# A change to a kernel

A Trainium2 kernel in raw Bass. Each change is traced through the code before it is run; then its result is given, and at the end why.

## The inputs

From the reference program:

~~~python
D_MODEL = 1024
BATCH = 1
SEQ = 256
DEPTH = 2
DEC_BATCH = 1
DEC_SEQ = 32
PAST_LEN = 256
CHUNK = 64
N_EVEN = (DEPTH + 1) // 2
N_ODD = DEPTH // 2
NORM_EPS = 1e-6
CONV_W = 4
DA = 512
NB_A = 8
DBLK_A = DA // NB_A
LRU_C = 8.0
HB = 8
DHB = 64
DB = HB * DHB
N_PREV_CHUNKS = 8
BAND_PAST = N_PREV_CHUNKS * CHUNK
MAX_REL = 128
HC = 8
DK = 128
DV = 128
DCK = HC * DK
DCV = HC * DV
N_QKV = 2 * DCK + DCV
DELTA_CHUNK = 64
N_EXPERTS = 64
TOP_K = 8
N_GROUPS = 8
TOPK_GROUPS = 4
D_EXPERT = 256
D_SHARED = 256
ROUTE_SCALE = 2.5
IN0 = 2 * DA + 3 * DB
IN1 = N_QKV + DCV + 2 * HC
kernel_name = 'hybrid_streaming_encoder_step'
~~~

The reference program's inputs, by name, type and shape:

~~~text
x_prompt: float32 [1, 256, 1024]
x_sample: float32 [1, 32, 1024]
c_prompt: float32 [1, 1024]
c_sample: float32 [1, 1024]
cache_b_k: float32 [1, 1, 256, 8, 64]
cache_b_v: float32 [1, 1, 256, 8, 64]
state_a_conv: float32 [1, 1, 3, 512]
state_a_h: float32 [1, 1, 512]
state_c_conv: float32 [1, 1, 3, 3072]
state_c_S: float32 [1, 1, 8, 128, 128]
norm1_g: float32 [2, 1024]
norm2_g: float32 [2, 1024]
final_g: float32 [1024]
w_mod: float32 [2, 1024, 6144]
b_mod: float32 [2, 6144]
w_in0: float32 [1, 1024, 2560]
w_out0: float32 [1, 1024, 1024]
a_conv_w: float32 [1, 4, 512]
a_conv_b: float32 [1, 512]
a_w_r: float32 [1, 8, 64, 64]
a_b_r: float32 [1, 512]
a_w_i: float32 [1, 8, 64, 64]
a_b_i: float32 [1, 512]
a_lambda: float32 [1, 512]
b_rel_bias: float32 [1, 8, 257]
w_in1: float32 [1, 1024, 4112]
w_out1: float32 [1, 1024, 1024]
c_conv_w: float32 [1, 4, 3072]
c_A_log: float32 [1, 8]
c_dt_bias: float32 [1, 8]
c_norm_g: float32 [1, 128]
router_w: float32 [2, 1024, 64]
router_bias: float32 [2, 64]
e_w_gate: float32 [2, 64, 1024, 256]
e_w_up: float32 [2, 64, 1024, 256]
e_w_down: float32 [2, 64, 256, 1024]
s_w_gate: float32 [2, 1024, 256]
s_w_up: float32 [2, 1024, 256]
s_w_down: float32 [2, 256, 1024]
~~~

## The kernel

This version passes the check below. Parts that the changes do not touch are left out, as marked.

~~~python
import numpy as np
import concourse.bass as bass
# ... lines 3 to 8 stand in the diff
D, NP_, NS, T = 1024, 256, 32, 288
KC = D // 128
GROUPS = [(0, NP_), (NP_, T)]
TILES = [(0, 128), (128, 128), (256, 32)]
CH, EPS = 64, 1e-6
HB, DHB, HC = 8, 64, 8
NE, EG, TOPK, DE = 64, 8, 8, 256
CAP = 96
LIM = 4096
XPAD = NP_ + NS + 6
SEG = NP_ + 3
XW = XPAD - 3
# ... lines 21 to 29 stand in the diff
    at, out = 0, {}
    for name, w in widths.items():
        out[name] = (at, at + w)
        at += w
    return out, at
CST, CST_N = places(CST_W)
# ... lines 36 to 59 left out
def build(nc, t):
    sem = {n: nc.alloc_semaphore(n) for n in SEMS}
# ... lines 62 to 68 left out
    cst = sb("cst", [128, CST_N])
# ... lines 70 to 72 left out
    ycat = sb("ycat", [128, KC, T])
# ... lines 74 to 81 left out
    ps = [nc.alloc_psum_tensor(f"ps{b}", [128, 512], F32) for b in range(8)]
    def C(name, p=128):
        return cst[0:p, CST[name][0]:CST[name][1]]
# ... lines 85 to 98 left out
    ident, ones = C("ident"), C("ones")
    place = [0]
    cv = carver(place)
# ... lines 102 to 113 left out
    cv = carver(place)
    qf, kf, vf, zf = (cv(HC, T) for _ in range(4))
    kdec = cv(3, HC, 128)
    share = cv(1, 5400)[:, 0, :]
    uu = share[:, 0:3072].rearrange("p (t h v) -> p t h v", t=3, h=HC)
# ... lines 119 to 122 left out
    lbuf = cv(2, 512)
    SQ0 = place[0]
    nbuf, xbuf, dbuf, ybuf, ubuf, kbe, vbe, egb = (cv(2, 512) for _ in range(8))
    sqb = arena[:, SQ0:SQ0 + 16 * T].rearrange("p (c x) -> p c x", c=16)
    kdcol = cv(3, 8)
    gtm, btm, spt, gcol, glast, begc = (cv(3, 8) for _ in range(6))
    spw = cv(6, 24)
    sdec = cv(5, HC)
    def att(t):
        P = TILES[t][1]
        return atm[:, t * 1024:t * 1024 + HC * P].rearrange("p (h i) -> p h i", h=HC)
    def four(buf, P):
        return buf[:, 0:4 * P].rearrange("p (h i) -> p h i", h=4)
    place = [0]
    cv = carver(place)
    ysh = cv(3, D)
# ... lines 139 to 151 stand in the diff
    rowi = cv(3, 8).bitcast(I32)
    idx = cv(NE, 3).bitcast(I32)
    icg = cv(2, 1).bitcast(I32)
# ... lines 155 to 160 stand in the diff
            self.eng, self.own, self.n = eng, own, {}
        def go(self, ins, name=None):
            name = name or self.own
            self.n[name] = self.n.get(name, 0) + 1
            ins.then_inc(sem[name], 1)
            self.last = name
        def __call__(self, ins, name=None):
# ... lines 168 to 173 left out
    with nc.Block() as block:
        @block.sync
        def _(sp):
# ... lines 177 to 223 left out
            def moe_loads(l):
# ... lines 225 to 243 left out
                with sp.If(more > 0):
                    sp.wait_ge(sem["dn"], NE * (l + 1))
                    with sp.Fori(0, 2) as bb:
                        with sp.Fori(0, NE) as e:
                            sp.wait_ge(sem[f"od{l}"], bb * NE + e + 1)
                            for n in range(3):
                                sp.dma_start(ring[:, n, :], at(w, e, 3, W0 + n)).then_inc(sem[f"ow{l}"], 16)
                    sp.wait_ge(sem[f"od{l}"], 2 * NE + 1)
# ... lines 252 to 263 left out
        def _(pe):
# ... lines 265 to 327 left out
            def scores(n):
                j, hd = units[n]
# ... lines 330 to 369 left out
            def moe(l):
# ... lines 371 to 409 left out
                pe.wait_ge(sem["mask"], l + 1)
# ... lines 411 to 415 left out
                for jj, (t0, PP) in enumerate(TILES):
                    last = mm(ps[7][:, 192:256], ones[0:PP, :], msk[0:PP, jj, :], start=(jj == 0), stop=(jj == 2))
                last.then_inc(sem["rank_ps"], 1)
                def slot_tables(sel_name, ps_name, base):
                    for g in range(8):
# ... lines 421 to 428 stand in the diff
                pe.wait_ge(sem["shd_sb"], 3 * (l + 1))
                def take(e, p):
                    pe.wait_ge(sem[f"xg{p}"], e * 8 + (8 * (B - p) + 16))
                    for k in range(KC):
                        last = tr(ps[4 + k // 4][:, (k % 4) * CAP:(k % 4 + 1) * CAP],
# ... lines 434 to 444 left out
                def hidden(e):
                    pe.wait_ge(sem["hd"], e + (B + 1))
# ... lines 447 to 488 left out
                with pe.If(more > 0):
# ... lines 490 to 492 left out
                    with pe.Fori(0, 2) as bb:
                        for g in range(8):
# ... lines 495 to 502 stand in the diff
                            J = bb * NE + e
                            pe.wait_ge(s("og"), J * 16 + 16)
                            for k in range(KC):
                                last = tr(ps[4 + k // 4][:, (k % 4) * CAP:(k % 4 + 1) * CAP],
                                          xgb[0:CAP, 0, k * 128:(k + 1) * 128], ident[0:CAP, 0:CAP])
# ... lines 508 to 547 left out
            for j, (t0, P) in enumerate(TILES):
                mm(ps[6][0:P, 64 + j * 8:72 + j * 8], C("tri")[0:P, 0:P], gtm[0:P, j, :], start=True, stop=True)
                last = mm(ps[6][0:P, 96 + j * 8:104 + j * 8], C("same")[0:P, 0:P], gtm[0:P, j, :],
                          start=True, stop=True)
# ... lines 552 to 615 stand in the diff
            for n in range(10):
                c, g = n // 2, n % 2
# ... lines 618 to 625 left out
                for a in range(4):
                    hd = 4 * g + a
# ... lines 628 to 631 left out
                for a in range(4):
                    hd = 4 * g + a
                    mm(ob[:, a, :], st[:, hd, :], qf[:, hd, t0 + r0:t0 + r0 + R], start=True, stop=False)
                    last = mm(ob[:, a, :], uu[r0:r0 + R, j, hd, :], att(j)[r0:r0 + R, hd, r0:r0 + R],
                              start=False, stop=True)
                last.then_inc(sem["o_ps"], 1)
                for a in range(4):
                    hd = 4 * g + a
# ... lines 640 to 650 stand in the diff
            moe(1)
            sum_squares(4)
        @block.scalar
        def _(act):
            A = nc.scalar.activation
# ... lines 656 to 677 left out
            def mod_rows(l, b, bank):
# ... lines 679 to 681 left out
                A(modrow[0:2, b % 2, :], ps[bank][0:2, :], ACT.Copy).then_inc(sem["mod_row"], 1)
# ... lines 683 to 685 left out
            for i in range(16):
                act.wait_ge(sem["proj_ps"], i + 1)
                src, c = ps[i % 4], i % 4
                if i < 4:
                    (A(xpad[:, c, 3:3 + NP_], src[:, 0:NP_], ACT.Copy))
                    A(xpad[:, c, SEG + 3:SEG + 3 + NS], src[:, NP_:T], ACT.Copy).then_inc(sem["proj_ev"], 1)
                elif i < 8:
                    A(gaT[:, c, :], src[:, 0:T], ACT.Copy).then_inc(sem["proj_ev"], 1)
                elif i < 12:
                    A(qT[:, c, :], src[:, 0:T], ACT.Copy).then_inc(sem["proj_ev"], 1)
                else:
                    (A(ksT[:, c, NP_:T], src[:, NP_:T], ACT.Copy))
                    A(kT[:, c, :], src[:, 0:T], ACT.Copy).then_inc(sem["proj_ev"], 1)
# ... lines 699 to 713 left out
            for c in range(4):
                ins = A(tt_[:, c, :], rg[:, c, :], ACT.Tanh, scale=lamw[:, 7, c:c + 1])
# ... lines 716 to 719 left out
            for n in range(24):
                j, hd = n // 8, n % 8
# ... lines 722 to 730 left out
                for kt, K in kts:
                    ins = A(pT[0:K, n % 2, kt, 0:P], ps[2 + n % 2][0:K, kt * 128:kt * 128 + P], ACT.Copy)
                    if kt == kts[-1][0]:
                        ins.then_inc(sem["pt_sb"], 1)
# ... lines 735 to 740 left out
            def moe(l):
# ... lines 742 to 747 left out
                for j, (t0, P) in enumerate(TILES):
                    ins = A(lg[0:P, j, :], ps[6][0:P, j * 64:(j + 1) * 64], ACT.Copy)
                    L(ins, "act")
                L(A(score, lg, ACT.Sigmoid), "score")
                for j, (t0, P) in enumerate(TILES):
                    act.wait_ge(sem["tm_ps"], 3 * l + j + 1)
                    for hf in range(2):
                        ins = A(gb[0:P, j, hf * 512:(hf + 1) * 512], ps[2 * j + hf][0:P, :], ACT.Copy)
# ... lines 756 to 777 left out
                def rows(e, p, old):
# ... lines 779 to 781 left out
                    A(yb[0:CAP, p, 0:512], ps[0][0:CAP, :], ACT.Copy).then_inc(sem["ya_e"], 1)
                def step(e0, i=None):
# ... lines 784 to 787 left out
                    if e0:
                        act.wait_ge(sem["hd"], e + B)
# ... lines 790 to 803 left out
                with act.If(more > 0):
                    s = lambda n: sem[f"{n}{l}"]
                    with act.Fori(0, 2) as bb:
                        with act.Fori(0, NE) as e:
                            J = bb * NE + e
                            act.wait_ge(s("ovp"), J * 4 + 1)
                            for hf in range(2):
                                ins = A(xgT[:, 0, 4 * hf:4 * hf + 4, :],
                                        ps[4 + hf][:, 0:4 * CAP].rearrange("p (k s) -> p k s", k=4), ACT.Copy)
                            ins.then_inc(s("ova"), 1)
# ... lines 814 to 816 left out
                            A(hidT, ps[3][:, 0:2 * CAP].rearrange("p (a s) -> p a s", a=2), ACT.Copy).then_inc(s("ova"), 1)
                            act.wait_ge(s("ovp"), J * 4 + 4)
                            for hf in range(2):
                                ins = A(yb[0:CAP, 0, hf * 512:(hf + 1) * 512], ps[hf][0:CAP, :], ACT.Copy)
                            ins.then_inc(s("ova"), 1)
# ... lines 822 to 832 left out
            for i in range(32):
# ... lines 834 to 836 left out
                if i < 24:
# ... lines 838 to 840 left out
                    A(raw[:, n % 2, c, SEG + 3:SEG + 3 + NS], src[:, NP_:T], ACT.Copy).then_inc(sem["proj_ev"], 1)
# ... lines 842 to 846 left out
            L(A(spw[:, 1, :], spw[:, 0, :], ACT.Exp), "ab_act")
            for j, (t0, P) in enumerate(TILES):
                (A(btm[0:P, j, :], ps[6][0:P, j * 16 + 8:j * 16 + 16], ACT.Sigmoid))
            L(A(spw[:, 5, 0:8], M("alog"), ACT.Exp), "ab_act")
# ... lines 851 to 882 stand in the diff
                r0, R = (64 * (c % 2), 64) if c < 4 else (0, 32)
# ... lines 884 to 894 stand in the diff
        @block.vector
        def _(dve):
            V = nc.vector
            L = Chain(dve, "dve")
            def tt(o, a, b, op):
                return V.tensor_tensor(o, a, b, op)
            def ts(o, a, s1, s2, op0, op1=None):
                return V.tensor_scalar(o, a, s1, s2, op0, op1) if op1 is not None else V.tensor_scalar(o, a, s1, None, op0)
# ... lines 903 to 937 left out
            def apply_norm(k, l, which):
# ... lines 939 to 943 left out
                for c in range(KC):
                    for g, (a, b) in enumerate(GROUPS):
                        lastop = c == KC - 1 and g == 1
                        if l is None:
                            ins = ts(h[:, c, a:b], h[:, c, a:b], M("norms")[:, 32 + c:33 + c], None, ALU.mult)
                        else:
                            ins = ts(h[:, c, a:b], h[:, c, a:b], scale1[:, l, which, c, g:g + 1],
# ... lines 951 to 990 left out
            for n in range(24):
                j, hd = n // 8, n % 8
                t0, P = TILES[j]
                nk = (128, 256, T)[j]
                bias = (biasP0, biasP1, biasS)[j]
# ... lines 996 to 1012 left out
            def moe(l):
# ... lines 1014 to 1022 left out
                for j in range(3):
                    for g in range(8):
                        ins = V.max(top2[:, j, g, :], selv[:, j, g * 8:(g + 1) * 8])
# ... lines 1026 to 1044 left out
                                      imm_value=-3e30))
                L(tt(msk, tmp2, tmp1, ALU.is_lt), "mask")
                L(tt(gates, score, msk, ALU.mult))
# ... lines 1048 to 1056 stand in the diff
                L(ts(flagi[0:1, 0:1], cntf[0:1, 64:65], float(CAP), None, ALU.is_gt), "flag")
                L(V.memset(rk, 0.0))
                for j, (t0, P) in enumerate(TILES):
                    L(V.tensor_copy(rk[0:P, j, :], ps[7][0:P, j * 64:(j + 1) * 64]))
                L(V.tensor_tensor_scan(start, ones[:, 0:NE], cntf[:, 0:NE], 0.0, ALU.mult, ALU.add))
# ... lines 1062 to 1064 left out
                base_ = start.unsqueeze(1).broadcast_to([128, 3, NE])
                L(tt(tmp1, rk, base_, ALU.add))
                L(tt(tmp1, tmp1, msk, ALU.mult))
                for j in range(3):
                    L(V.max(rowif[:, j, :], tmp1[:, j, :]))
# ... lines 1070 to 1092 stand in the diff
                        chain(tt(f, f, shift, ALU.add))
                    return V.tensor_copy(ix[:, :, 2:3], f.unsqueeze(2))
                dve.wait_ge(sem["sel_ps"], 8 * l + 8)
                L(tables(L, None))
                def copy_gather(e, p, wait):
                    if wait:
# ... lines 1099 to 1101 left out
                def copy_scatter(e, p, wait):
                    if wait:
# ... lines 1104 to 1106 left out
                def take(e, p, wait):
                    dve.wait_ge(sem["trx"], e + (B + 1))
                    if wait:
# ... lines 1110 to 1112 left out
                def hidden_T(e, wait):
                    dve.wait_ge(sem["trh"], e + (B + 1))
                    if wait:
                        dve.wait_ge(sem["dn"], e + B)
                    V.tensor_copy(hidT, ps[3][:, 0:2 * CAP].rearrange("p (a s) -> p a s", a=2)).then_inc(sem["ht"], 1)
                def rows(e, p, wait):
                    copy_scatter(e, p, wait)
                    dve.wait_ge(sem["dn"], e + (B + 1))
                    V.tensor_copy(yb[0:CAP, p, 512:1024], ps[1][0:CAP, :]).then_inc(sem["yb_e"], 1)
                def step(e0, i=None):
# ... lines 1123 to 1132 left out
                    gate = idx[0:CAP, e, 1:2] if i is None else idx[0:CAP, bass.ds(e, 1), 1:2].rearrange("p a b -> p (a b)")
                    stt(hid[0:CAP], ps[2][0:CAP, DE:2 * DE], gate.bitcast(F32), silu_b[0:CAP], ALU.mult, ALU.mult)\
                        .then_inc(sem["hd"], 1)
# ... lines 1136 to 1152 left out
                with dve.If(more > 0):
                    s = lambda n: sem[f"{n}{l}"]
# ... lines 1155 to 1175 stand in the diff
                            dve.wait_ge(s("od"), J + 1)
                            V.tensor_copy(ico[0:CAP, :].unsqueeze(1), idx[0:CAP, bass.ds(e, 1), :]).then_inc(s("ovd"), 1)
# ... lines 1178 to 1188 left out
                for j, (t0, P) in enumerate(TILES):
                    dve.wait_ge(sem["acc_ps"], 3 * l + j + 1)
                    for k in range(KC):
                        ins = stt(x[:, k, t0:t0 + P], ps[2 * j + k // 4][:, (k % 4) * 128:(k % 4) * 128 + P],
# ... lines 1193 to 1211 left out
                    L(V.tensor_copy(cc3[:, i, 1, :], r[:, SEG + NS:SEG + NS + 3]), "cc" if i == 23 else None)
# ... lines 1213 to 1234 left out
            for j, (t0, P) in enumerate(TILES):
                L(V.tensor_copy(gcol[0:P, j, :], ps[6][0:P, 64 + j * 8:72 + j * 8]))
                L(tt(glast[0:P, j, :], ps[6][0:P, 96 + j * 8:104 + j * 8], gcol[0:P, j, :], ALU.subtract),
                  "gcum_e" if j == 2 else None)
            dve.wait_ge(sem["ab_act"], 3)
            L(tt(begc, begc, btm, ALU.mult), "gdec")
            dve.wait_ge(sem["csilu"], 6)
# ... lines 1242 to 1288 stand in the diff
                j = c // 2
                r0, R = (64 * (c % 2), 64) if c < 4 else (0, 32)
                hsl = slice(4 * g, 4 * g + 4)
                st = sst[:, 0 if c < 4 else 1, :, :]
                dve.wait_ge(sem["ws_ps"], n + 1)
                L(tt(uu[r0:r0 + R, j, hsl, :], uu[r0:r0 + R, j, hsl, :],
                     ps[3 * (n % 2)][r0:r0 + R, :].rearrange("p (h v) -> p h v", h=4), ALU.subtract), "vn")
                dve.wait_ge(sem["su_ps"], n + 1)
                for a in range(4):
                    hd = 4 * g + a
                    L(stt(st[:, hd, :], st[:, hd, :], sdec[:, c, hd:hd + 1], ps[2 + 3 * (n % 2)][:, a * 128:(a + 1) * 128],
# ... lines 1300 to 1309 stand in the diff
            apply_norm(3, 1, 1)
            moe(1)
# ... lines 1312 to 1314 left out
        def _(po):
# ... lines 1316 to 1325 left out
            def moe(l):
# ... lines 1327 to 1333 left out
                def fetch(e, p, wait):
                    if wait:
                        po.wait_ge(sem["trx"], e + (B - 1))
                    po.wait_ge(sem["ig"], e + (B + 1))
                    po.sem_inc(sem["passed"], 1)
                    gather(icg[0:CAP, p, 0:1], xgb[0:CAP, p, :], H2, T - 1).then_inc(sem[f"xg{p}"], 16)
                def store(e, p):
# ... lines 1341 to 1343 left out
                    po.sem_inc(sem["passed"], 1)
# ... lines 1345 to 1366 left out
                with po.If(more > 0):
                    s = lambda n: sem[f"{n}{l}"]
                    po.sem_inc(s("od"), 1)
                    with po.Fori(0, 2) as bb:
                        with po.Fori(0, NE) as e:
                            J = bb * NE + e
                            po.wait_ge(s("ovd"), J * 2 + 1)
                            po.sem_inc(sem["passed"], 1)
                            gather(ico[0:CAP, 0:1], xgb[0:CAP, 0, :], H2, T - 1).then_inc(s("og"), 16)
                            po.wait_ge(s("ova"), J * 4 + 4)
                            po.sem_inc(sem["passed"], 1)
                            scatter(ico[0:CAP, 2:3], Y, yb[0:CAP, 0, :], T * TOPK - 1).then_inc(s("osc"), 16)
                            po.wait_ge(s("osc"), J * 16 + 16)
                            po.sem_inc(s("od"), 1)
                po.wait_ge(sem["rowi"], l + 1)
                for n in range(24):
                    j, k = n // 8, n % 8
                    P = TILES[j][1]
                    if n >= 4:
# ... lines 1386 to 1402 stand in the diff
            for g in range(2):
                po.dma_start(t["S"][g, :, :, :], sst[:, g, :, :]).then_inc(sem["st_small"], 16)
            po.wait_ge(sem["st_small"], 16 * 5)
            moe(1)
def constants():
    c = np.zeros((128, CST_N), np.float32)
    m, i = np.arange(128)[:, None], np.arange(128)[None, :]
    def put(name, v):
        c[:, CST[name][0]:CST[name][1]] = v
# ... lines 1412 to 1414 left out
    put("same", m // CH == i // CH)
    put("mask", np.concatenate([(m // (2 * s) == i // (2 * s)) & (i // s % 2 == 1) & (m // s % 2 == 0)
                                for s in LEVELS], axis=1))
    put("before", m < i)
# ... lines 1419 to 1427 stand in the diff
    from concourse.bass_utils import run_bass_kernel_spmd
    a = {k: np.asarray(v) for k, v in inputs.items()}
# ... lines 1430 to 1445 left out
    def put(name, v):
        small[:, SML[name][0]:SML[name][1]] = v
# ... lines 1448 to 1507 left out
    S = r["S"].transpose(0, 2, 1, 3)
# ... lines 1509 to 1513 left out
~~~

## The check

Each version is built for the chip and then run in the instruction-level simulator with its race detector on. The run must end, and the outputs must be finite and agree with the reference within bounds. A version can fail by a data race, a semaphore race, a deadlock, NaN or inf, wrong values, a read of memory that it has not written, or a refusal by the build. The simulator fills memory that was never written with NaN and refuses most reads of bytes that still belong to an earlier tile.

## Change 1, to the kernel above

~~~diff
--- before.py
+++ after.py
@@ -3,6 +3,7 @@
 from concourse import mybir
 F32 = mybir.dt.float32
 I32 = mybir.dt.int32
+BF16 = mybir.dt.bfloat16
 ALU = mybir.AluOpType
 ACT = mybir.ActivationFunctionType
 AX = mybir.AxisListType
@@ -21,9 +22,11 @@
 UNIT = 2048
 NU = 6
 LEVELS = [1, 2, 4, 8, 16, 32]
+LEV_N = [6, 6, 5]
+STEP0 = [0, 12, 24]
 assert T % CAP == 0 and T // CAP == 3
-CST_W = dict(ident=128, ones=128, tri=128, same=128, mask=6 * 128, before=128, lower=64, iota=T, tok=3,
-             slot=1, eps=2)
+CST_W = dict(ident=128, ones=128, tri=128, same=128, mask=6 * 128, before=128, lower=64, iota=T,
+             slot=1, eps=2, pick=31, l2=2)
 SML_W = dict(cond=16, norms=40, bmod=96, aconv=16, aconvb=4, abr=4, abi=4, alam=4, ah0=4, astate=12,
              cconv=96, cstate=72, cnorm=1, alog=8, dtb=8, rb=128, router=1024, wab=128)
 def places(widths):
@@ -139,13 +142,14 @@
     xgb, yb = cv(2, D), cv(2, D)
     xgT = cv(2, KC, CAP)
     gb = cv(4, D)
-    selb = cv(2, 3, 8 * CAP)
+    selb = cv(2, 3, 4 * CAP).bitcast(BF16)
     silu_b, hid = cv(1, DE)[:, 0, :], cv(1, DE)[:, 0, :]
     hidT = cv(2, CAP)
     shs, shu_, shh_, shT = cv(3, DE), cv(3, DE), cv(3, DE), cv(3, 2, 128)
     lg, score, selv, msk, gates, rk, tmp1, tmp2 = (cv(3, NE) for _ in range(8))
     top2, gsc, gcmp, geq, grk, top8, gsum = cv(3, 8, 8), cv(3, 8), cv(3, 8, 8), cv(3, 8, 8), cv(3, 8), cv(3, 8), cv(3, 1)
-    tg = cv(3, NE, 2)
+    tg = cv(3, NE, 3).bitcast(BF16)
+    rkb, slots = cv(3, NE // 2).bitcast(BF16), cv(1, CAP // 2)[:, 0, :].bitcast(BF16)
     idxf = cv(2, NE)
     rowif = cv(3, 8)
     cntf, start, srow = cv(1, 66)[:, 0, :], cv(1, NE)[:, 0, :], cv(1, NE)[:, 0, :]
@@ -155,6 +159,7 @@
     ics = cv(2, 1).bitcast(I32)
     ico = cv(1, 3)[:, 0, :].bitcast(I32)
     flagi = sb("flagi", [1, 1], I32)
+    rk_flat, rkb_flat = rk.rearrange("p a b -> p (a b)"), rkb.rearrange("p a b -> p (a b)")
     H2, Y = t["H2"], t["Y"]
     class Chain:
         def __init__(self, eng, own):
@@ -421,8 +426,8 @@
                         pe.wait_ge(sem[sel_name], base + g + 1)
                         for e in range(8):
                             for j, (t0, P) in enumerate(TILES):
-                                last = mm(ps[6][0:CAP, (8 * g + e) * 2:(8 * g + e) * 2 + 2],
-                                          selb[0:P, g % 2, j, e * CAP:(e + 1) * CAP], tg[0:P, j, 8 * g + e, :],
+                                last = mm(ps[6][0:CAP, (8 * g + e) * 5:(8 * g + e) * 5 + 5],
+                                          selb[0:P, g % 2, j, e * CAP:(e + 1) * CAP], tg[0:P, j, 8 * g + e, 0:5],
                                           start=(j == 0), stop=(j == 2))
                         last.then_inc(sem[ps_name], 1)
                 slot_tables("sel", "sel_ps", 8 * l)
@@ -495,8 +500,8 @@
                             pe.wait_ge(s("osel"), bb * 8 + (g + 1))
                             for e in range(8):
                                 for j, (t0, P) in enumerate(TILES):
-                                    last = mm(ps[6][0:CAP, (8 * g + e) * 2:(8 * g + e) * 2 + 2],
-                                              selb[0:P, g % 2, j, e * CAP:(e + 1) * CAP], tg[0:P, j, 8 * g + e, :],
+                                    last = mm(ps[6][0:CAP, (8 * g + e) * 5:(8 * g + e) * 5 + 5],
+                                              selb[0:P, g % 2, j, e * CAP:(e + 1) * CAP], tg[0:P, j, 8 * g + e, 0:5],
                                               start=(j == 0), stop=(j == 2))
                             last.then_inc(s("osel_ps"), 1)
                         with pe.Fori(0, NE) as e:
@@ -552,64 +557,74 @@
             last.then_inc(sem["gcum_ps"], 1)
             pe.wait_ge(sem["proj_ev"], 48)
             for n in range(16):
-                pe.wait_ge(sem["lsq"], n // 4 + 1)
-                if n >= 4:
-                    pe.wait_ge(sem["lrms"], n - 3)
-                mm(ps[n % 4][:, 0:T], ones, sqb[:, n, :], start=True, stop=True).then_inc(sem["lss"], 1)
-            batches = [(j, g) for j in range(3) for g in range(2)]
-            for n, (j, g) in enumerate(batches):
-                t0, P = TILES[j]
-                hs = range(4 * g, 4 * g + 4)
+                if n % 4 == 0:
+                    pe.wait_ge(sem["lsq"], n // 4 + 1)
+                last = mm(ps[0][0:16, 0:T], C("pick")[:, 15 - n:31 - n], sqb[:, n, :], start=(n == 0), stop=(n == 15))
+            last.then_inc(sem["lss"], 1)
+            for n in range(16):
+                pe.wait_ge(sem["qk_n"], max(n - 2, 1))
+                mm(ps[1 + n % 4][:, 0:T], ident[0:16, n:n + 1].broadcast_to([16, 128]), lbuf[0:16, 0, 0:T],
+                   start=True, stop=True).then_inc(sem["lss"], 1)
+            for j, (t0, P) in enumerate(TILES):
                 blk = lambda b: ps[b][:, 0:4 * P].rearrange("p (h i) -> p h i", h=4)
-                if n:
-                    pe.wait_ge(sem["batch"], n)
-                else:
-                    pe.wait_ge(sem["qk_n"], 16)
-                    pe.wait_ge(sem["gdec"], 1)
-                for a, hd in enumerate(hs):
-                    last = mm(blk(0)[:, a, :], gtm[0:P, j, hd:hd + 1].broadcast_to([P, 128]), C("tri")[0:P, 0:P],
-                              start=True, stop=True)
-                last.then_inc(sem["gb_ps"], 1)
-                for a, hd in enumerate(hs):
-                    last = mm(blk(1)[0:P, a, :], btm[0:P, j, hd:hd + 1].broadcast_to([P, P]), ident[0:P, 0:P],
-                              start=True, stop=True)
-                for a, hd in enumerate(hs):
-                    last = mm(blk(2)[0:P, a, :], kf[:, hd, t0:t0 + P], kf[:, hd, t0:t0 + P], start=True, stop=True)
-                for a, hd in enumerate(hs):
-                    last = mm(blk(3)[0:P, a, :], kf[:, hd, t0:t0 + P], qf[:, hd, t0:t0 + P], start=True, stop=True)
-                last.then_inc(sem["kk_ps"], 1)
-                for a, hd in enumerate(hs):
-                    tr(ps[4][0:P, a * 128:(a + 1) * 128], kf[:, hd, t0:t0 + P], ident)
-                    last = tr(ps[5][0:P, a * 128:(a + 1) * 128], vf[:, hd, t0:t0 + P], ident)
-                last.then_inc(sem["tk_ps"], 1)
-                levels = LEVELS if P == 128 else LEVELS[:5]
-                done = sum(6 if TILES[jj][1] == 128 else 5 for jj, _ in batches[:n])
-                u_ = lambda buf: four(buf, P)
-                for s_, sz in enumerate(levels):
-                    m = done + s_
-                    pe.wait_ge(sem["um"], m + 1)
-                    pe.wait_ge(sem["xd"], m + n + 1)
+                u_ = lambda buf: four(buf, P)[0:P]
+                for g in range(2):
+                    n = 2 * j + g
+                    hs = range(4 * g, 4 * g + 4)
+                    if g:
+                        pe.wait_ge(sem["tk_sb"], n)
+                        pe.wait_ge(sem["gb_e"], n)
+                    elif j:
+                        pe.wait_ge(sem["batch"], n)
+                    else:
+                        pe.wait_ge(sem["qk_n"], 17)
+                        pe.wait_ge(sem["gdec"], 1)
+                    for a, hd in enumerate(hs):
+                        last = mm(blk(0)[:, a, :], gtm[0:P, j, hd:hd + 1].broadcast_to([P, 128]), C("tri")[0:P, 0:P],
+                                  start=True, stop=True)
+                    last.then_inc(sem["gb_ps"], 1)
+                    for a, hd in enumerate(hs):
+                        mm(blk(1)[0:P, a, :], btm[0:P, j, hd:hd + 1].broadcast_to([P, P]), ident[0:P, 0:P],
+                           start=True, stop=True)
+                    for a, hd in enumerate(hs):
+                        mm(blk(2)[0:P, a, :], kf[:, hd, t0:t0 + P], kf[:, hd, t0:t0 + P], start=True, stop=True)
+                    for a, hd in enumerate(hs):
+                        last = mm(blk(3)[0:P, a, :], kf[:, hd, t0:t0 + P], qf[:, hd, t0:t0 + P], start=True, stop=True)
+                    last.then_inc(sem["kk_ps"], 1)
+                    for a, hd in enumerate(hs):
+                        tr(ps[4][0:P, a * 128:(a + 1) * 128], kf[:, hd, t0:t0 + P], ident)
+                        last = tr(ps[5][0:P, a * 128:(a + 1) * 128], vf[:, hd, t0:t0 + P], ident)
+                    last.then_inc(sem["tk_ps"], 1)
+                for lv in range(LEV_N[j]):
+                    for g in range(2):
+                        m = STEP0[j] + 2 * lv + g
+                        pe.wait_ge(sem["um"], m + 1)
+                        pe.wait_ge(sem["xd"], 2 * (j + 1) + STEP0[j] if lv == 0 else 2 * (j + 1) + m - 1)
+                        for a in range(4):
+                            last = mm(blk(6 + g)[0:P, a, :], u_(ubuf[:, g, :])[:, a, :], u_(dbuf[:, g, :])[:, a, :],
+                                      start=True, stop=True)
+                        last.then_inc(sem["y_ps"], 1)
+                    for g in range(2):
+                        pe.wait_ge(sem["y_sb"], STEP0[j] + 2 * lv + g + 1)
+                        if lv == 0 and g:
+                            pe.wait_ge(sem["tk_sb"], 2 * (j + 1))
+                        for a in range(4):
+                            mm(blk(2 * g)[0:P, a, :], u_(xbuf[:, g, :])[:, a, :], u_(ybuf[:, g, :])[:, a, :],
+                               start=True, stop=True)
+                        for a in range(4):
+                            last = mm(blk(2 * g + 1)[0:P, a, :], u_(ybuf[:, g, :])[:, a, :], u_(xbuf[:, g, :])[:, a, :],
+                                      start=True, stop=True)
+                        last.then_inc(sem["z_ps"], 1)
+                for g in range(2):
+                    pe.wait_ge(sem["xd"], 2 * (j + 1) + STEP0[j] + 2 * LEV_N[j] - 1 + g)
+                    pe.wait_ge(sem["tk_sb"], 2 * (j + 1))
                     for a in range(4):
-                        last = mm(blk(6)[0:P, a, :], u_(ubuf[:, m % 2, :])[0:P, a, :], u_(dbuf[:, 0, :])[0:P, a, :],
+                        mm(ps[4 + 2 * g][0:P, a * 128:(a + 1) * 128], u_(xbuf[:, g, :])[:, a, :],
+                           vbe[0:P, g, a * 128:(a + 1) * 128], start=True, stop=True)
+                    for a in range(4):
+                        last = mm(blk(5 + 2 * g)[:, a, :], kbe[0:P, g, a * 128:(a + 1) * 128], u_(xbuf[:, g, :])[:, a, :],
                                   start=True, stop=True)
-                    last.then_inc(sem["y_ps"], 1)
-                    pe.wait_ge(sem["y_sb"], m + 1)
-                    for a in range(4):
-                        mm(blk(0)[0:P, a, :], u_(xbuf[:, 0, :])[0:P, a, :], u_(ybuf[:, 0, :])[0:P, a, :],
-                           start=True, stop=True)
-                    for a in range(4):
-                        last = mm(blk(1)[0:P, a, :], u_(ybuf[:, 0, :])[0:P, a, :], u_(xbuf[:, 0, :])[0:P, a, :],
-                                  start=True, stop=True)
-                    last.then_inc(sem["z_ps"], 1)
-                pe.wait_ge(sem["xd"], done + len(levels) + n + 1)
-                pe.wait_ge(sem["tk_sb"], n + 1)
-                for a in range(4):
-                    mm(ps[2][0:P, a * 128:(a + 1) * 128], u_(xbuf[:, 0, :])[0:P, a, :], vbe[0:P, 0, a * 128:(a + 1) * 128],
-                       start=True, stop=True)
-                for a in range(4):
-                    last = mm(blk(3)[:, a, :], kbe[0:P, 0, a * 128:(a + 1) * 128], u_(xbuf[:, 0, :])[0:P, a, :],
-                              start=True, stop=True)
-                last.then_inc(sem["u_ps"], 1)
+                    last.then_inc(sem["u_ps"], 1)
             pe.wait_ge(sem["batch"], 6)
             pe.wait_ge(sem["s0"], 1)
             pe.wait_ge(sem["ld_state"], 16)
@@ -640,11 +655,14 @@
                     last = mm(ps[sbk][:, a * 128:(a + 1) * 128], kdec[r0:r0 + R, j, hd, :], uu[r0:r0 + R, j, hd, :],
                               start=True, stop=True)
                 last.then_inc(sem["su_ps"], 1)
+            pe.wait_ge(sem["osq"], 1)
             for n in range(8):
-                pe.wait_ge(sem["osq"], 1)
-                if n >= 4:
-                    pe.wait_ge(sem["orms"], n - 3)
-                mm(ps[4 + n % 4][:, 0:T], ones, vf[:, n, :], start=True, stop=True).then_inc(sem["oss"], 1)
+                last = mm(ps[6][0:8, 0:T], C("pick")[:, 15 - n:23 - n], vf[:, n, :], start=(n == 0), stop=(n == 7))
+            last.then_inc(sem["oss"], 1)
+            for n in range(8):
+                pe.wait_ge(sem["on"], max(n - 2, 1))
+                mm(ps[n % 4][:, 0:T], ident[0:8, n:n + 1].broadcast_to([8, 128]), lbuf[0:8, 0, 0:T],
+                   start=True, stop=True).then_inc(sem["oss"], 1)
             pe.wait_ge(sem["ozs"], 1)
             project(U_OUT1, 8, 8, ycat, "out_x")
             sum_squares(3)
@@ -851,32 +869,26 @@
             act.wait_ge(sem["gcum_e"], 1)
             A(begc, gcol, ACT.Exp)
             L(A(kdcol, glast, ACT.Exp), "ab_act")
-            for n in range(16):
-                act.wait_ge(sem["lss"], n + 1)
-                if n >= 2:
-                    act.wait_ge(sem["qk_n"], n - 1)
-                sc = 128.0 if n < 8 else 1.0
-                L(A(lbuf[:, n % 2, 0:T], ps[n % 4][:, 0:T], ACT.Sqrt, scale=sc,
-                    bias=C("eps")[:, 1:2] if n < 8 else C("eps")[:, 0:1]), "lrms")
-            lv = 0
-            for n in range(6):
-                j, g = n // 2, n % 2
-                t0, P = TILES[j]
-                act.wait_ge(sem["gb_ps"], n + 1)
-                if n:
-                    act.wait_ge(sem["tk_sb"], n)
-                L(A(four(egb[:, 0, :], P), ps[0][:, 0:4 * P].rearrange("p (h i) -> p h i", h=4), ACT.Exp), "gb_e")
-                act.wait_ge(sem["ldif"], n + 1)
-                L(A(four(lbuf[:, 0, :], P)[0:P], four(lbuf[:, 0, :], P)[0:P], ACT.Exp), "lexp")
-                for s_ in range(6 if P == 128 else 5):
-                    act.wait_ge(sem["y_ps"], lv + 1)
-                    L(A(four(ybuf[:, 0, :], P)[0:P], ps[6][0:P, 0:4 * P].rearrange("p (h i) -> p h i", h=4),
-                        ACT.Copy), "y_sb")
-                    lv += 1
-                act.wait_ge(sem["u_ps"], n + 1)
-                L(A(uu[0:P, j, 4 * g:4 * g + 4, :], ps[2][0:P, :].rearrange("p (h v) -> p h v", h=4), ACT.Copy), "act")
-                L(A(h[:, 4 * g:4 * g + 4, t0:t0 + P], ps[3][:, 0:4 * P].rearrange("p (h i) -> p h i", h=4), ACT.Copy),
-                  "batch")
+            act.wait_ge(sem["lss"], 1)
+            L(A(lbuf[0:16, 0, 0:T], ps[0][0:16, 0:T], ACT.Sqrt, scale=C("l2", 16)[:, 0:1], bias=C("l2", 16)[:, 1:2]), "lrms")
+            for j, (t0, P) in enumerate(TILES):
+                blk = lambda b: ps[b][:, 0:4 * P].rearrange("p (h i) -> p h i", h=4)
+                for g in range(2):
+                    n = 2 * j + g
+                    act.wait_ge(sem["gb_ps"], n + 1)
+                    if n >= 2:
+                        act.wait_ge(sem["tk_sb"], n - 1)
+                    L(A(four(egb[:, g, :], P), blk(0), ACT.Exp), "gb_e")
+                    act.wait_ge(sem["ldif"], n + 1)
+                    L(A(four(lbuf[:, g, :], P)[0:P], four(lbuf[:, g, :], P)[0:P], ACT.Exp), "lexp")
+                for m in range(STEP0[j], STEP0[j] + 2 * LEV_N[j]):
+                    act.wait_ge(sem["y_ps"], m + 1)
+                    L.go(A(four(ybuf[:, m % 2, :], P)[0:P], blk(6 + m % 2)[0:P], ACT.Copy), "y_sb")
+                for g in range(2):
+                    act.wait_ge(sem["u_ps"], 2 * j + g + 1)
+                    L(A(uu[0:P, j, 4 * g:4 * g + 4, :], ps[4 + 2 * g][0:P, :].rearrange("p (h v) -> p h v", h=4), ACT.Copy),
+                      "act")
+                    L(A(h[:, 4 * g:4 * g + 4, t0:t0 + P], blk(5 + 2 * g), ACT.Copy), "batch")
             for n in range(10):
                 c, g = n // 2, n % 2
                 t0 = TILES[c // 2][0]
@@ -884,11 +896,8 @@
                 act.wait_ge(sem["o_ps"], n + 1)
                 L(A(ycat[:, 4 * g:4 * g + 4, t0 + r0:t0 + r0 + R],
                     ps[1 + 3 * (n % 2)][:, 0:4 * R].rearrange("p (h i) -> p h i", h=4), ACT.Copy), "o_sb")
-            for n in range(8):
-                act.wait_ge(sem["oss"], n + 1)
-                if n >= 2:
-                    act.wait_ge(sem["on"], n - 1)
-                L(A(lbuf[:, n % 2, 0:T], ps[4 + n % 4][:, 0:T], ACT.Sqrt, scale=1.0 / 128, bias=C("eps")[:, 0:1]), "orms")
+            act.wait_ge(sem["oss"], 1)
+            L(A(lbuf[0:8, 0, 0:T], ps[6][0:8, 0:T], ACT.Sqrt, scale=1.0 / 128, bias=C("eps", 8)[:, 0:1]), "orms")
             norm_root(3)
             moe(1)
             norm_root(4)
@@ -1048,9 +1057,15 @@
                 L(V.reduce_sum(gsum[:, :, :], gates, AX.X))
                 L(V.reciprocal(gsum[:, :, :], gsum[:, :, :]))
                 L(tt(gates, gates, gsum.broadcast_to([128, 3, NE]), ALU.mult))
-                L(ts(tg[:, :, :, 1:2], gates.unsqueeze(3), 2.5, None, ALU.mult))
+                L(ts(gates, gates, 2.5, None, ALU.mult))
+                L(V.tensor_copy(tg[:, :, :, 2:3], gates.unsqueeze(3)))
+                for c in (3, 4):
+                    L(tt(gates.unsqueeze(3), gates.unsqueeze(3), tg[:, :, :, c - 1:c], ALU.subtract))
+                    L(V.tensor_copy(tg[:, :, :, c:c + 1], gates.unsqueeze(3)))
                 for j in range(3):
-                    L(V.tensor_copy(tg[:, j, :, 0:1], C("tok")[:, j:j + 1].unsqueeze(2).broadcast_to([128, NE, 1])))
+                    L(V.tensor_copy(tg[:, j, :, 0:1], C("slot").unsqueeze(2).broadcast_to([128, NE, 1])))
+                    L(V.memset(tg[:, j, :, 1:2], float(128 * j - LIM)))
+                L(V.tensor_copy(slots, C("iota")[:, 0:CAP]))
                 dve.wait_ge(sem["rank_ps"], l + 1)
                 L(V.tensor_copy(cntf[:, 0:NE], ps[7][:, 192:256]))
                 L(V.reduce_max(cntf[0:1, 64:65], cntf[0:1, 0:NE], AX.X))
@@ -1070,23 +1085,27 @@
                 L(ts(rowi[:, :, :], rowif, -1.0, None, ALU.add), "rowi")
                 L(stt(rk, rk, 1.0, msk, ALU.add, ALU.mult))
                 L(ts(rk, rk, -1.0, None, ALU.add))
-                def one_hots(g, off, sem_, wait):
+                L(V.tensor_copy(rkb_flat, rk_flat))
+                def one_hots(g, sem_, wait):
                     if wait is not None:
                         dve.wait_ge(*wait)
                     for j, (t0, P) in enumerate(TILES):
                         o = selb[0:P, g % 2, j, :].rearrange("p (e s) -> p e s", e=8)
-                        io = cst[0:P, bass.ds(off, CAP)] if not isinstance(off, int) else cst[0:P, off:off + CAP]
-                        ins = tt(o, io.unsqueeze(1).broadcast_to([P, 8, CAP]),
-                                 rk[0:P, j, 8 * g:8 * g + 8].unsqueeze(2).broadcast_to([P, 8, CAP]), ALU.is_equal)
+                        ins = tt(o, slots[0:P].unsqueeze(1).broadcast_to([P, 8, CAP]),
+                                 rkb[0:P, j, 8 * g:8 * g + 8].unsqueeze(2).broadcast_to([P, 8, CAP]), ALU.is_equal)
                     ins.then_inc(sem_, 1)
                 for g in range(8):
-                    one_hots(g, CST["iota"][0], sem["sel"], (sem["sel_ps"], 8 * l + g - 1) if 8 * l + g >= 2 else None)
+                    one_hots(g, sem["sel"], (sem["sel_ps"], 8 * l + g - 1) if 8 * l + g >= 2 else None)
                 def tables(chain, shift):
-                    tabs = ps[6][0:CAP, 0:2 * NE].rearrange("p (e c) -> p e c", c=2)
+                    tabs = ps[6][0:CAP, 0:5 * NE].rearrange("p (e c) -> p e c", c=5)
                     f, ix = idxf[0:CAP, 0, :], idx[0:CAP]
                     chain(ts(f.unsqueeze(2), tabs[:, :, 0:1], float(LIM), None, ALU.add))
+                    chain(tt(f.unsqueeze(2), f.unsqueeze(2), tabs[:, :, 1:2], ALU.add))
                     chain(V.tensor_copy(ix[:, :, 0:1], f.unsqueeze(2)))
-                    chain(V.tensor_copy(ix[:, :, 1:2].bitcast(F32), tabs[:, :, 1:2]))
+                    gate = ix[:, :, 1:2].bitcast(F32)
+                    chain(V.tensor_copy(gate, tabs[:, :, 2:3]))
+                    chain(tt(gate, gate, tabs[:, :, 3:4], ALU.add))
+                    chain(tt(gate, gate, tabs[:, :, 4:5], ALU.add))
                     chain(ts(f, f, float(LIM), 65536.0, ALU.is_ge, ALU.mult))
                     chain(tt(f, f, srow[0:CAP], ALU.add))
                     if shift is not None:
@@ -1155,21 +1174,23 @@
                     for p in range(2):
                         dve.wait_ge(sem[f"ysc{p}"], 8 * (B + NE))
                     with dve.Fori(0, 2) as bb:
-                        for g in range(8):
-                            if g >= 2:
-                                dve.wait_ge(s("osel_ps"), bb * 8 + (g - 1))
-                            else:
-                                dve.wait_ge(s("od"), bb * NE + 1)
-                            one_hots(g, bb * CAP + (CST["iota"][0] + CAP), s("osel"), None)
-                        dve.wait_ge(s("osel_ps"), bb * 8 + 8)
                         cnt = [0]
                         def chain(ins):
                             cnt[0] += 1
                             ins.then_inc(s("ovi"), 1)
-                            dve.wait_ge(s("ovi"), bb * 7 + cnt[0])
+                            dve.wait_ge(s("ovi"), bb * 11 + cnt[0])
+                        dve.wait_ge(s("od"), bb * NE + 1)
+                        dve.sem_inc(sem["passed"], 1)
+                        chain(tt(rkb_flat, rk_flat, cst[:, bass.ds(bb * CAP + (CST["iota"][0] + CAP), 1)]
+                                 .broadcast_to([128, 3 * NE]), ALU.subtract))
+                        for g in range(8):
+                            if g >= 2:
+                                dve.wait_ge(s("osel_ps"), bb * 8 + (g - 1))
+                            one_hots(g, s("osel"), None)
+                        dve.wait_ge(s("osel_ps"), bb * 8 + 8)
                         chain(tables(chain, cst[0:CAP, bass.ds(bb * CAP + (CST["iota"][0] + CAP), 1)]
                                      .broadcast_to([CAP, NE])))
-                        assert cnt[0] == 7, cnt
+                        assert cnt[0] == 11, cnt
                         dve.sem_inc(sem["passed"], 1)
                         with dve.Fori(0, NE) as e:
                             J = bb * NE + e
@@ -1242,47 +1263,50 @@
             for n in range(4):
                 src = (qf, kf)[n // 2][:, 4 * (n % 2):4 * (n % 2) + 4, :]
                 L(tt(sqb[:, 4 * n:4 * n + 4, :], src, src, ALU.mult), "lsq")
+            dve.wait_ge(sem["lrms"], 1)
+            L(V.reciprocal(lbuf[0:16, 0, 0:T], lbuf[0:16, 0, 0:T]), "qk_n")
             for n in range(16):
                 v = (qf, kf)[n // 8][:, n % 8, :]
-                dve.wait_ge(sem["lrms"], n + 1)
-                L(V.reciprocal(lbuf[:, n % 2, 0:T], lbuf[:, n % 2, 0:T]))
-                L(tt(v, v, lbuf[:, n % 2, 0:T], ALU.mult), "qk_n")
-            lv = 0
-            for n in range(6):
-                j, g = n // 2, n % 2
-                t0, P = TILES[j]
+                dve.wait_ge(sem["lss"], n + 2)
+                L.go(tt(v, v, ps[1 + n % 4][:, 0:T], ALU.mult), "qk_n")
+            dve.wait_ge(sem["qk_n"], 17)
+            for j, (t0, P) in enumerate(TILES):
                 f = lambda b: four(b, P)[0:P]
                 pb = lambda b: ps[b][0:P, 0:4 * P].rearrange("p (h i) -> p h i", h=4)
-                hsl = slice(4 * g, 4 * g + 4)
-                dve.wait_ge(sem["gb_e"], n + 1)
-                if n:
-                    dve.wait_ge(sem["um"], lv)
-                    dve.wait_ge(sem["u_ps"], n)
-                L(tt(f(lbuf[:, 0, :]), pb(0), gcol[0:P, j, hsl].unsqueeze(2).broadcast_to([P, 4, P]), ALU.subtract))
-                L(ts(f(lbuf[:, 0, :]), f(lbuf[:, 0, :]), 0.0, None, ALU.min), "ldif")
-                L(V.tensor_copy(f(xbuf[:, 0, :]), ident[0:P, 0:P].unsqueeze(1).broadcast_to([P, 4, P])))
-                L(V.tensor_copy(f(dbuf[:, 0, :]), ident[0:P, 0:P].unsqueeze(1).broadcast_to([P, 4, P])), "xd")
-                dve.wait_ge(sem["lexp"], n + 1)
-                L(tt(f(lbuf[:, 0, :]), f(lbuf[:, 0, :]), C("tri")[0:P, 0:P].unsqueeze(1).broadcast_to([P, 4, P]), ALU.mult))
-                dve.wait_ge(sem["kk_ps"], n + 1)
-                L(tt(f(nbuf[:, 0, :]), pb(2), f(lbuf[:, 0, :]), ALU.mult))
-                L(tt(f(nbuf[:, 0, :]), f(nbuf[:, 0, :]), pb(1), ALU.mult), "nmat")
-                L(tt(att(j)[0:P, hsl, :], pb(3), f(lbuf[:, 0, :]), ALU.mult), "dve")
-                eg = four(egb[:, 0, :], P)
-                L(tt(qf[:, hsl, t0:t0 + P], qf[:, hsl, t0:t0 + P], eg, ALU.mult))
-                for cc, col in ((2 * j, 63), (2 * j + 1, 127)) if j < 2 else ((4, 31),):
-                    L(V.tensor_copy(sdec[:, cc, hsl].unsqueeze(2), eg[:, :, col:col + 1]))
-                dve.wait_ge(sem["tk_ps"], n + 1)
-                tk = lambda b: ps[b][0:P, :].rearrange("p (h d) -> p h d", h=4)
-                bc = lambda v: v[0:P, j, hsl].unsqueeze(2).broadcast_to([P, 4, 128])
-                L(tt(kbe[0:P, 0, :].rearrange("p (h d) -> p h d", h=4), tk(4), bc(begc), ALU.mult))
-                L(tt(kdec[0:P, j, hsl, :], tk(4), bc(kdcol), ALU.mult))
-                L(tt(vbe[0:P, 0, :].rearrange("p (h d) -> p h d", h=4), tk(5), bc(btm), ALU.mult), "tk_sb")
-                for s_ in range(6 if P == 128 else 5):
-                    dve.wait_ge(sem["z_ps"], lv + 1)
-                    L(tt(f(dbuf[:, 0, :]), f(dbuf[:, 0, :]), pb(0), ALU.subtract))
-                    L(tt(f(xbuf[:, 0, :]), f(xbuf[:, 0, :]), pb(1), ALU.subtract), "xd")
-                    lv += 1
+                for g in range(2):
+                    n = 2 * j + g
+                    hsl = slice(4 * g, 4 * g + 4)
+                    dve.wait_ge(sem["gb_e"], n + 1)
+                    if j:
+                        dve.wait_ge(sem["u_ps"], n - 1)
+                    L(tt(f(lbuf[:, g, :]), pb(0), gcol[0:P, j, hsl].unsqueeze(2).broadcast_to([P, 4, P]), ALU.subtract))
+                    L(ts(f(lbuf[:, g, :]), f(lbuf[:, g, :]), 0.0, None, ALU.min), "ldif")
+                    L.go(V.tensor_copy(f(xbuf[:, g, :]), ident[0:P, 0:P].unsqueeze(1).broadcast_to([P, 4, P])))
+                    L(V.tensor_copy(f(dbuf[:, g, :]), ident[0:P, 0:P].unsqueeze(1).broadcast_to([P, 4, P])), "xd")
+                    dve.wait_ge(sem["lexp"], n + 1)
+                    L(tt(f(lbuf[:, g, :]), f(lbuf[:, g, :]), C("tri")[0:P, 0:P].unsqueeze(1).broadcast_to([P, 4, P]),
+                         ALU.mult))
+                    dve.wait_ge(sem["kk_ps"], n + 1)
+                    L(tt(f(nbuf[:, g, :]), pb(2), f(lbuf[:, g, :]), ALU.mult))
+                    L(tt(f(nbuf[:, g, :]), f(nbuf[:, g, :]), pb(1), ALU.mult), "nmat")
+                    L.go(tt(att(j)[0:P, hsl, :], pb(3), f(lbuf[:, g, :]), ALU.mult))
+                    eg = four(egb[:, g, :], P)
+                    L.go(tt(qf[:, hsl, t0:t0 + P], qf[:, hsl, t0:t0 + P], eg, ALU.mult))
+                    for cc, col in ((2 * j, 63), (2 * j + 1, 127)) if j < 2 else ((4, 31),):
+                        L.go(V.tensor_copy(sdec[:, cc, hsl].unsqueeze(2), eg[:, :, col:col + 1]))
+                    dve.wait_ge(sem["tk_ps"], n + 1)
+                    tk = lambda b: ps[b][0:P, :].rearrange("p (h d) -> p h d", h=4)
+                    bc = lambda v: v[0:P, j, hsl].unsqueeze(2).broadcast_to([P, 4, 128])
+                    L.go(tt(kbe[0:P, g, :].rearrange("p (h d) -> p h d", h=4), tk(4), bc(begc), ALU.mult))
+                    L.go(tt(kdec[0:P, j, hsl, :], tk(4), bc(kdcol), ALU.mult))
+                    L(tt(vbe[0:P, g, :].rearrange("p (h d) -> p h d", h=4), tk(5), bc(btm), ALU.mult), "tk_sb")
+                for m in range(STEP0[j], STEP0[j] + 2 * LEV_N[j]):
+                    g = m % 2
+                    dve.wait_ge(sem["z_ps"], m + 1)
+                    if m >= STEP0[j] + 2:
+                        dve.wait_ge(sem["xd"], 2 * (j + 1) + m - 1)
+                    L.go(tt(f(dbuf[:, g, :]), f(dbuf[:, g, :]), pb(2 * g), ALU.subtract))
+                    L.go(tt(f(xbuf[:, g, :]), f(xbuf[:, g, :]), pb(2 * g + 1), ALU.subtract), "xd")
             dve.wait_ge(sem["batch"], 6)
             for n in range(10):
                 c, g = n // 2, n % 2
@@ -1300,10 +1324,12 @@
                           ALU.mult, ALU.add), "s_new" if a == 3 else None)
             dve.wait_ge(sem["o_sb"], 10)
             L(tt(vf, ycat[:, :, :], ycat[:, :, :], ALU.mult), "osq")
+            dve.wait_ge(sem["orms"], 1)
+            L(V.reciprocal(lbuf[0:8, 0, 0:T], lbuf[0:8, 0, 0:T]), "on")
             for n in range(8):
-                dve.wait_ge(sem["orms"], n + 1)
-                L(V.reciprocal(lbuf[:, n % 2, 0:T], lbuf[:, n % 2, 0:T]))
-                L(tt(ycat[:, n, :], ycat[:, n, :], lbuf[:, n % 2, 0:T], ALU.mult), "on")
+                dve.wait_ge(sem["oss"], n + 2)
+                L.go(tt(ycat[:, n, :], ycat[:, n, :], ps[n % 4][:, 0:T], ALU.mult), "on")
+            dve.wait_ge(sem["on"], 9)
             L(stt(ycat[:, :, :], ycat[:, :, :], M("cnorm"), zf, ALU.mult, ALU.mult), "ozs")
             residual(8, 1)
             squares(3)
@@ -1386,17 +1412,17 @@
                         po.wait_ge(sem["cb"], 24 * l + n - 3)
                     gather(rowi[0:P, j, k:k + 1], gb[0:P, n % 4, :], Y, T * TOPK - 1).then_inc(sem[f"got{n % 4}"], 16)
             moe(0)
-            lv = 0
-            for n in range(6):
-                P = TILES[n // 2][1]
+            for j, (t0, P) in enumerate(TILES):
                 f = lambda v: v[0:P, 0:4 * P].rearrange("p (h i) -> p h i", h=4)
-                po.wait_ge(sem["nmat"], n + 1)
-                for k in range(6 if P == 128 else 5):
-                    if lv >= 2:
-                        po.wait_ge(sem["y_ps"], lv - 1)
-                    m = C("mask")[0:P, k * 128:k * 128 + P].unsqueeze(1).broadcast_to([P, 4, P])
-                    po.tensor_tensor(f(ubuf[:, lv % 2, :]), f(nbuf[:, 0, :]), m, ALU.mult).then_inc(sem["um"], 1)
-                    lv += 1
+                for lv in range(LEV_N[j]):
+                    for g in range(2):
+                        m = STEP0[j] + 2 * lv + g
+                        if lv == 0:
+                            po.wait_ge(sem["nmat"], 2 * j + g + 1)
+                        if m >= 2:
+                            po.wait_ge(sem["y_ps"], m - 1)
+                        mk = C("mask")[0:P, lv * 128:lv * 128 + P].unsqueeze(1).broadcast_to([P, 4, P])
+                        po.tensor_tensor(f(ubuf[:, g, :]), f(nbuf[:, g, :]), mk, ALU.mult).then_inc(sem["um"], 1)
             po.wait_ge(sem["cc"], 1)
             po.dma_start(t["cconv"], cc3[:, :, :, :]).then_inc(sem["st_small"], 16)
             po.wait_ge(sem["s_new"], 10)
@@ -1419,9 +1445,10 @@
     g = np.arange(8)
     put("lower", (g[None, :] < g[:, None]).reshape(1, 64))
     put("iota", np.arange(T))
-    put("tok", m + 128 * np.arange(3) - LIM)
     put("slot", m)
     put("eps", np.array([EPS, 128 * EPS]))
+    put("pick", np.arange(31) == 15)
+    put("l2", np.where(m < HC, 128.0, 1.0) * np.array([1.0, EPS]))
     return c
 def kernel(**inputs):
     import concourse.bacc as bacc
~~~

### Trace

1. The diff, in order.
   - BF16, `LEV_N`, `STEP0`; constants lose `tok` and gain `pick` (31) and `l2` (2).
   - `selb`, `tg`, new `rkb` and `slots` become bf16 views; flat views of `rk` and `rkb`.
   - PE slot tables go from 2 to 5 columns in ps[6], in both the normal and the overflow pass.
   - PE norm: one 16-row sum in ps[0], then 16 broadcasts in ps[1..4]. The batch loop handles two head groups per tile, with banks 0–7.
   - PE output norm: ps[6] rows 0–7, then broadcasts in ps[0..3].
   - ACT: one square root per norm, paired batches.
   - DVE: gate split, `rkb`, `tables`, overflow chain (7 to 11), norms, paired batches with `L.go`.
   - Pool: `um` order. Host constants.

2. Constants. `pick` is 1 at column 15. The slice `15 - n:31 - n` has local column i = n set: n=0 gives 15:31, n=15 gives 0:16. `15 - n:23 - n` works for n=0..7. `l2` rows below 8 are (128, 128·EPS), the rest (1, EPS), matching the removed `sc` and eps choice. No printed line still reads `tok`. The constant row grows by 30 words.

3. Carving. `selb` falls from 4608 to 2304 words; `tg` grows 384 to 576; `rkb` adds 96 and `slots` 48, a net shrink. In bf16 the shapes are [2,3,768], [3,64,6], [3,64] and [96]. Matmuls read `tg[..., 0:5]`, and columns 0..4 are written: 0 and 1 per j, 2 by the copy, 3 and 4 by the loop. Column 5 is never read. `slots` and `rkb` are rewritten in every `moe` before `one_hots`.

4. Are the bf16 values exact? Slots 0–127 fit 8 bits. `128 * j - LIM` is -4096, -3968 (31·128), -3840 (15·256), all exact. An empty slot yields 0 + 4096 + 0 = LIM, as before. The gate is three successive bf16 residues, added back in fp32. Ranks above 256 may round in `rkb`, but not to anything below 96. In overflow, rk minus 96 or 192 lies between -193 and 191, exact. Both matmul operands are bf16 and PSUM output is fp32; 64·5 = 320 columns fit the 512-column bank. Each `tables` instruction has at most one PSUM tensor input.

5. Overflow chain count: the `rkb` subtract 1; add LIM, add column 1, index copy make 4; three gate operations 7; `is_ge`, `srow`, `shift` 10; the returned copy 11. The assertion holds, and `bb * 11` matches. Can `rkb` be rewritten while bb=0 hot rows read it? `dve.wait_ge(s("osel_ps"), bb * 8 + 8)` ends that pass, and PE needed every `osel` first. The same wait frees `selb`.

6. Q/K norm. PE increments `lss` once for ps[0]; ACT waits 1, DVE reciprocal makes `qk_n` 1. Broadcast n waits `max(n - 2, 1)`: n=4 waits 2, so multiply 0 has left ps[1]; n=15 waits 13, so multiply 11 has left ps[4]. DVE waits `lss` n+2, last 17. The stationary operand, column n of the identity repeated, returns row n of `lbuf`. `lbuf` is next written after `wait_ge(sem["qk_n"], 17)`, hence after all broadcasts. `sqb`, which overlays `nbuf` through half of `ubuf`, is consumed before `lss` 1.

7. Prologue banks. g=0 fills 0–5. For g=1 PE waits `tk_sb` n and `gb_e` n, so 1 and 1 in tile 0. DVE's `L.go` reads of bank 3 and of ps[4] carry no wait of their own; does `tk_sb` cover them? The Trainium skill gives VectorE a strict FIFO, and `tk_sb` sits on the `vbe` product, issued after the last of them. ACT reads bank 0 before `gb_e`, and DVE waits `gb_e` before reading that same bank, so the two readers do not collide.

8. First level, tile 0: could z for g=0 overwrite banks 0 and 1 while the g=1 prologue is still read? Both y products precede it. The second waits `um` 2; Pool waits `nmat` 2, issued after DVE read banks 0 and 1. For banks 2 and 3 the added `tk_sb` 2 wait closes the `att` read.

9. Later levels. Middle: tile 0, lv=3, g=1, m=7. PE waits `um` 8 and `xd` 2+7-1=8: two prologue increments plus steps 0–5, so step 5 of the same group has landed. y bank 7 was read at `y_sb` 6, awaited in the previous level. DVE waits `z_ps` 8 and `xd` 8 before the in-place subtracts. ACT rewrites `ybuf` after y_ps 8, which follows z of m=5 on PE, where the skill says matmuls complete in order. Pool waits `y_ps` 6 before reusing `ubuf[1]`. Last: tile 2, m=33, `xd` wait 38 = 6 prologues + steps 0–31.

10. Tail and tile change. Tile 0 waits `xd` 13 then 14, out of 2+12. g=0 writes ps[4], ps[5], free by `tk_sb` 2; g=1 writes ps[6], ps[7], free by `y_sb` 12. Tile 1 waits `batch` 2, when ACT has drained 4–7. DVE waits `u_ps` 1, then 2, before rewriting that group's `xbuf`, `kbe` and `vbe`. `nbuf` is free too, since u follows every y, which follows every `um`. ACT rewrites `egb[g]` after `tk_sb` n-1, the last reader two batches ago.

11. Is there a cycle? PE g=1 needs `tk_sb` 1; DVE needs only g=0 products, `gb_e` 1 and `lexp` 1. Pool issues m=0 on `nmat` 1, m=1 on `nmat` 2, and m=2 on `y_ps` 1. PE reaches each y with its predecessor z issued. ACT's level loop begins after both `lexp`, which DVE feeds without needing y. No cycle. STEP0 sums (12, 12, 10) match 34 `um`.

12. Read-after-write under `L.go`: `xbuf` and `dbuf` are guarded by the `xd` wait; `kbe`, `kdec` and `vbe` touch separate memory; `qf` as multiplied by `eg`, and `sdec`, are read only after `batch` 6. `Chain.__call__`'s body is left out, but `go` keeps the per-name counts.

13. Output norm. `osq` follows every recurrence read, so banks 0–3 are free; ps[6] was drained by `batch` 6. n=7 waits `on` 5, i.e. multiply 3. DVE waits `oss` n+2, last 9, then `on` 9 before `ozs`. `lbuf` has no other live reader.

14. Weighing: no place leaves a fault. The riskiest new access is z for g=1 over bank 3, still read by the unawaited `att` product; `pe.wait_ge(sem["tk_sb"], 2 * (j + 1))` closes it. Residual doubt lies in builder acceptance of the size-changing bitcasts. The forecast is a pass.

Verdict before the run: it passes the check (chance of passing: 83 in 100).

### Result

The version passed the check.

## Why change 1 passed

A near version failed with a data race:

~~~text
PsumBankConflict: PSUM bank conflict (core 0): PE WRITE(ps3) and the earlier DVE READ(ps3) both use PSUM bank 3, partitions 0-31, and nothing orders them: the earlier instruction is DVE instruction #1072 and engine PE is only synchronized with DVE instructions through #1071.
Prior Instruction I-7704 : DVE TensorTensor wait:S[nmat]>=2 out=[dt.float32@arena_set+15872:[[29400, 128], [1, 512]]] in=[dt.float32@ps3_set:[[512, 128], [1, 512]], dt.float32@arena_set+20248:[[29400, 128], [1, 512]]] op=AluOpType.mult  update:S[dve]++1
[cut]
~~~

From that version to this one:

~~~diff
--- before.py
+++ after.py
@@ -607,4 +607,6 @@
                     for g in range(2):
                         pe.wait_ge(sem["y_sb"], STEP0[j] + 2 * lv + g + 1)
+                        if lv == 0 and g:
+                            pe.wait_ge(sem["tk_sb"], 2 * (j + 1))
                         for a in range(4):
                             mm(blk(2 * g)[0:P, a, :], u_(xbuf[:, g, :])[:, a, :], u_(ybuf[:, g, :])[:, a, :],
~~~

The weakest place is tile 0, level 0: for `g` = 1, z writes `blk(2 * g)` and `blk(2 * g + 1)`, which are banks 2 and 3. The DVE prologue still reads bank 3 in `L.go(tt(att(j)[0:P, hsl, :], pb(3), f(lbuf[:, g, :]), ALU.mult))`.

Without the inserted lines, PE learns of DVE progress through `um`. Pool issues m = 1 after `nmat` 2, so `um` 2 covers DVE up to the second `nmat` product, which reads bank 1. The `att` product comes after it. The `xd` wait at this level asks for 2, an earlier point still. The message agrees: DVE I-7704 carries `wait:S[nmat]>=2`, reads ps3 and is #1072, while PE is synchronized only through #1071, likely the `nmat` product itself.

`pe.wait_ge(sem["tk_sb"], 2 * (j + 1))` asks for 2 in tile 0. That increment sits on the `vbe` product, issued after the `att` read on DVE. For `g` = 0, banks 0 and 1 are already free by `nmat` 2; later levels are held by `xd`.

The deciding rule is on the PSUM skill page and in the message: a TensorE write and a VectorE read must not meet in one bank and quadrant, so something must order them. The chip itself was not run.

The trace in hindsight. The forecast was right. Step 8 decided it: it separated banks 0 and 1, closed by `um` 2 and `nmat` 2, from bank 3, closed by `tk_sb` 2. Step 14 then named the very access that the near version's message reports.

The recounts hold: 11 chain steps, 34 `um` increments, `xd` 8 at m = 7 and 38 at m = 33.

Step 12 notes that the body of `Chain.__call__` is left out. Its ordering of the `L(...)` calls therefore rests on unseen lines, though the message's `wait:S[nmat]>=2` on the next instruction agrees with it. The pass settles step 14's doubt about whether the builder accepts the bitcasts.

To carry over. When a per-instruction wait on one engine is dropped and two groups share PSUM banks, check for each bank's next TensorE write that its awaited semaphore is raised after the last read of that bank, not merely after a neighbouring read.
